# A change to a kernel

A Trainium2 kernel in Tile. Each change is traced through the code before it is run; then its result is given, and at the end why.

## The inputs

From the reference program:

~~~python
D_MODEL = 1024
BATCH = 1
SEQ = 256
DEPTH = 2
MIX_WIDTH = D_MODEL
ATTN_WIDTH = MIX_WIDTH // 2
POOL_WIDTH = MIX_WIDTH - ATTN_WIDTH
HEAD_DIM = 64
N_HEADS = ATTN_WIDTH // HEAD_DIM
N_KV_HEADS = 2
GROUP = N_HEADS // N_KV_HEADS
KV_WIDTH = N_KV_HEADS * HEAD_DIM
WINDOW = 128
BLOCK = 128
ROT_DIM = HEAD_DIM // 4
ROPE_THETA = 500000.0
POOL_WINDOWS = (2, 4, 8, 16)
N_POOL_GROUPS = len(POOL_WINDOWS)
POOL_GROUP_WIDTH = POOL_WIDTH // N_POOL_GROUPS
IN_WIDTH = ATTN_WIDTH + 2 * KV_WIDTH + POOL_WIDTH
D_FF = ((int(np.ceil(8 * D_MODEL / 3)) + 255) // 256) * 256
N_MOD = 6
EPS = 1e-6
NEG_INF = -1e30
MLA_HEADS = 4
MLA_NOPE = 128
MLA_ROPE = 64
MLA_V = 128
MLA_Q_RANK = 384
MLA_KV_RANK = 256
MLA_ROPE_BASE = 10000.0
Q_BLOCK = 128
GLA_HEADS = 4
GLA_DK = 32
GLA_DV = 64
GLA_GATE_RANK = 16
GLA_GATE_NORM = 16.0
GLA_CHUNK = 64
RET_HEADS = 4
RET_DK = 32
RET_DV = 64
RET_CHUNK = 64
RET_ROPE_BASE = 10000.0
D_IN = sum(IN_SIZES)
D_FF_2 = 2816
CONV_W = 3
def setup_inputs(seed=0):
    out = dict(first_inputs(seed))
    for name, value in second_inputs(seed + 1).items():
        if name != "x":
            out[name + "_2"] = value
    return out
def setup_inputs(seed=0):
    import zlib
    import numpy as np
    out = dict(_drawn_inputs(seed))
    spreads = {}
    factors = {'g_pre_mix': 3.156,
     'g_pre_ffn': 2.994,
     'mla_q_norm_2': 8.0,
     'mla_kv_norm_2': 4.106,
     'mla_out_norm_2': 4.298,
     'gla_b_gate_2': 8.0,
     'gla_out_norm_2': 8.0,
     'ret_out_norm_2': 8.0,
     'ffn_norm_2': 4.291,
     'ffn_conv_b_2': 6.21,
     'final_norm_2': 2.802}
    for name, (base, spread) in spreads.items():
        noise = np.random.default_rng([zlib.crc32(name.encode()), seed]).standard_normal(out[name].shape)
        drawn = base * np.exp(spread * noise) if base else spread * noise
        out[name] = __import__('jax').numpy.asarray(drawn.astype(out[name].dtype))
    for name, factor in factors.items():
        out[name] = (out[name] * factor).astype(out[name].dtype)
    return out
~~~

## The kernel

This version passes the check below. Parts that the changes do not touch are left out, as marked.

~~~python
from contextlib import ExitStack
import numpy as np
import concourse.bass as bass
import concourse.tile as tile
from concourse import mybir
from concourse._compat import with_exitstack
F32 = mybir.dt.float32
F32R = mybir.dt.float32r
BF16 = mybir.dt.bfloat16
I32 = mybir.dt.int32
AF = mybir.ActivationFunctionType
ALU = mybir.AluOpType
DBG = None
P = 128
D = 1024
KD = 8
DFF = 2816
NC = DFF // P
# ... lines 19 to 28 stand in the diff
    out["ident"] = np.eye(P, dtype=np.float32)
    bands = np.zeros((3, 4, P, P), np.float64)
    for g, w in enumerate((2, 4, 8, 16)):
        for t in range(2):
# ... lines 33 to 42 left out
    out["invf"] = np.tile(inv.astype(np.float32), (P, 2))
# ... lines 44 to 63 left out
    lm = np.zeros((P, 8, P), np.int32)
    for n, s in enumerate(LEVELS):
        upper = (i & s) != 0
        start = (i // s) * s
        end = start + s
        r = i[:, None]
        tm[:, n] = np.where(
            upper[None], (r >= start[None]) & (r <= i[None]), (r > i[None]) & (r < end[None])
# ... lines 72 to 82 stand in the diff
    nc = tc.nc
    act, dve, pool_e, pe, sp = nc.scalar, nc.vector, nc.gpsimd, nc.tensor, nc.sync
    cpool = ctx.enter_context(tc.tile_pool(name="cpool", bufs=1))
    wraw = ctx.enter_context(tc.tile_pool(name="wraw", bufs=RAW_BUFS))
    wsp = ctx.enter_context(tc.tile_pool(name="wsp", bufs=HI_BUFS))
    work = ctx.enter_context(tc.tile_pool(name="work", bufs=2))
    accp = ctx.enter_context(tc.tile_pool(name="accp", bufs=4, space=bass.MemoryType.PSUM))
    psp = ctx.enter_context(tc.tile_pool(name="psp", bufs=4, space=bass.MemoryType.PSUM))
    def acc_tile():
        return accp.tile([P, 512], F32, tag="acc", name="acc")
    def ps_tile():
        return psp.tile([P, 512], F32, tag="ps", name="ps")
    def stt(out, in0, scalar, in1, op0, op1):
        dve.scalar_tensor_tensor(out=out, in0=in0, scalar=scalar, in1=in1, op0=op0, op1=op1)
    def tt(out, in0, in1, op, eng=None):
        (eng or dve).tensor_tensor(out=out, in0=in0, in1=in1, op=op)
    def copy_act(out, in_, scale=1.0):
        act.activation(out=out, in_=in_, func=AF.Copy, scale=scale)
    def hi_lo(hi, lo, src):
        copy_act(hi, src)
        tt(lo, src, hi.bitcast(F32), ALU.subtract)
    def bcast(ap1d, n):
        return ap1d.rearrange("(o n) -> o n", o=1).to_broadcast([P, n])
    def dbg(name, ap):
        if DBG is not None:
            d = nc.dram_tensor("dbg_" + name, ap.shape, F32, kind="ExternalOutput").ap()
            DBG["dbg_" + name] = 1
            sp.dma_start(out=d, in_=ap)
    ident = cpool.tile([P, P], F32, name="ident")
    sp.dma_start(out=ident, in_=I["ident"])
    x_res = [cpool.tile([P, D], F32, name=f"x{t}") for t in range(2)]
    rows = cpool.tile([20, P], F32, name="rows")
    sp.dma_start(out=rows[0:8], in_=I["c"].rearrange("o (k p) -> (o k) p", p=P))
    sp.dma_start(out=rows[8:16], in_=I["pool_scale"].rearrange("l (k p) -> (l k) p", p=P))
    posi = cpool.tile([2, P], I32, name="posi")
    sp.dma_start(out=posi, in_=I["positions"].rearrange("o (t p) -> (o t) p", p=P))
    for t in range(2):
        sp.dma_start(out=x_res[t], in_=I["x"][0, t * P:(t + 1) * P, :])
    mhalf = cpool.tile([P, 8], F32, name="mhalf")
    pool_e.memset(mhalf, -0.5)
    ones_f = cpool.tile([P, P], F32, name="ones_f")
    pool_e.memset(ones_f, 1.0)
    ones = cpool.tile([P, P], F32R, name="ones")
    pool_e.tensor_copy(ones, ones_f)
    NH = NC // 2
# ... lines 128 to 133 left out
    xT_hi = cpool.tile([P, 2, KD, P], F32R, name="xT_hi")
    xT_lo = cpool.tile([P, 2, KD, P], F32R, name="xT_lo")
    def arena():
        parts = [cpool.tile([P, NH * 256], F32, tag=f"big{n}", name="arena") for n in range(4)]
        used = [0] * 4
        def take(*shape):
            n = int(np.prod(shape))
            w = next(i for i in range(4) if used[i] + n <= NH * 256)
            v = parts[w][:, used[w]:used[w] + n]
            used[w] += n
            if len(shape) == 2:
                v = v.rearrange("p (a b) -> p a b", b=shape[1])
            elif len(shape) == 3:
                v = v.rearrange("p (a b c) -> p a b c", b=shape[1], c=shape[2])
            return v
        return take
    def load_raw(src, a, n):
        raw = wraw.tile([P, CH], F32, tag="raw", name="raw")
        r = raw[:, :a * n].rearrange("p (a n) -> p a n", n=n)
        sp.dma_start(out=r, in_=src)
        return raw, r
    def load_split(src, a, n):
        raw, _ = load_raw(src, a, n)
        hi = wsp.tile([P, CH], F32R, tag="whi", name="whi")
        lo = wsp.tile([P, CH], F32R, tag="wlo", name="wlo")
# ... lines 159 to 162 left out
        pe.matmul(ps, lhsT=xh, rhs=wh, start=first, stop=False)
        pe.matmul(ps, lhsT=xh, rhs=wl, start=False, stop=False)
        pe.matmul(ps, lhsT=xl, rhs=wh, start=False, stop=last)
    def token_product(chunks, operand, done, rate=0):
        ps = {}
        held = {}
        n = len(chunks)
        for step in range(n + LAG):
            for t, j in ((0, step), (1, step - LAG)):
                if not 0 <= j < n:
                    continue
                src, a, width, items = chunks[j]
                if t == 0:
                    fill(int((j + 1) * rate) - int(j * rate))
                    held[j] = load_split(src, a, width)
                wh, wl = held[j]
                for idx, c0, c1, kt, key, first, last in items:
                    if first:
                        ps[t, key] = acc_tile()
                    xh, xl = operand(t, kt)
                    mm3(ps[t, key][:, :c1 - c0], xh, xl, wh[:, idx, c0:c1], wl[:, idx, c0:c1], first, last)
                    if last:
                        done(t, key, ps[t, key])
                if t == 1:
                    held.pop(j)
    def row_chunks(w, order):
        order = list(order)
        out_chunks = []
        for j, k in enumerate(order):
            items = [(0, half * 512, half * 512 + 512, k, half, j == 0, j == len(order) - 1) for half in range(2)]
            out_chunks.append((w[k * P:(k + 1) * P, :].rearrange("(k p) n -> p k n", p=P), 1, D, items))
        return out_chunks
    def col_chunks(w, blocks):
        out_chunks = []
        for key, c0, c1 in blocks:
            n = c1 - c0
            per = 4 if n <= 256 else 2
            for k0 in range(0, KD, per):
                src = w[k0 * P:(k0 + per) * P, c0:c1].rearrange("(k p) n -> p k n", p=P)
# ... lines 202 to 205 left out
    def fill(n):
        for _ in range(min(n, len(filler))):
            filler.pop(0)()
    x_operand = lambda t, kt: (xT_hi[:, t, kt, :], xT_lo[:, t, kt, :])
    def g_operand(g):
        return lambda t, kt: tuple(a[:, t * P:(t + 1) * P] for a in g_at(g, kt))
    def square_sum(src, n, acc):
        sq = work.tile([P, 512], BF16, tag="sq", name="sq", bufs=1)
        act.activation(out=sq[:, :n], in_=src, func=AF.Square, accum_out=acc)
# ... lines 215 to 227 stand in the diff
    def head_rstd(sq, heads, d):
        ss = work.tile([P, 8], F32, tag="hss", name="hss")
        dve.tensor_reduce(out=ss[:, :heads], in_=sq, axis=mybir.AxisListType.X, op=ALU.add)
        dve.tensor_scalar(out=ss[:, :heads], in0=ss[:, :heads], scalar1=1.0 / d, scalar2=EPS,
# ... lines 232 to 235 left out
    def to_xT(t, k0, src):
        ps = ps_tile()
        n = src.shape[-1] // P
        for k in range(n):
            pe.transpose(ps[:, k * P:(k + 1) * P], src[:, k * P:(k + 1) * P], ident)
        v = ps[:, :n * P].rearrange("p (k q) -> p k q", q=P)
# ... lines 242 to 255 stand in the diff
    act.activation(out=colT[:, :8], in_=ps[:, :8], func=AF.Silu)
    dve.tensor_copy(colT[:, 8:16], ps[:, 8:16])
# ... lines 258 to 282 stand in the diff
                              scalar2=None, op0=ALU.mult)
        magic = 1.5 * 2.0 ** 23
        dve.tensor_scalar(out=n, in0=ang, scalar1=float(1 / (2 * np.pi)), scalar2=magic, op0=ALU.mult, op1=ALU.add)
        dve.tensor_scalar(out=n, in0=n, scalar1=magic, scalar2=None, op0=ALU.subtract)
# ... lines 287 to 300 left out
        tt(c, c, m, ALU.add)
        dve.tensor_scalar(out=c, in0=c, scalar1=pi, scalar2=-pi, op0=ALU.min, op1=ALU.max)
        v = lambda a: a.rearrange("p (t f) -> p t f", t=2)
        act.activation(out=sn[:, :, 8:16], in_=v(ang), func=AF.Sin)
# ... lines 305 to 368 stand in the diff
        b = scr[:, heads:2 * heads, :]
        tt(a, dst[:, :, 0:16], cs[:, t:t + 1, :].to_broadcast(shape), ALU.mult)
        half = [P, heads, 8]
# ... lines 372 to 391 stand in the diff
            dbg(f"hT1_{l}_{t}", xT_hi[:, t].bitcast(F32))
        take = arena()
        prob1, probT1, prob0, probT0 = take(8, 256), take(2, 8, P), take(8, P), take(1, 8, P)
# ... lines 395 to 426 left out
        def on_q(t, ps):
# ... lines 428 to 481 left out
            def values():
                p4 = ps_tile()
                for h in range(8):
                    e = h // 4
                    for kb in range(nk):
                        pe.matmul(p4[64 * (h % 2):64 * (h % 2) + 64, (h // 2) * P:(h // 2) * P + P],
                                  lhsT=vz[kb if t else 0][:, 64 * e:64 * e + 64], rhs=probT[t][:, kb, h, :],
                                  start=kb == 0, stop=kb == nk - 1)
                hi_lo(xT_hi[:, t, 0:4, :], xT_lo[:, t, 0:4, :], p4.rearrange("p (k q) -> p k q", q=P))
# ... lines 491 to 496 left out
                      x_operand, on_proj, 2.4 if l == 0 else 1)
        for t in range(2):
            dbg(f"mT1_{l}_{t}", xT_hi[:, t].bitcast(F32))
# ... lines 500 to 534 stand in the diff
            cols = slice(c * P, c * P + P)
            ws = [load_split(w[:, cols].rearrange("(k p) n -> p k n", p=P), KD, P) for w in (wa, wb)]
            ps = acc_tile()
            for half, (wh, wl) in enumerate(ws):
                o = ps[:, half * 256:half * 256 + 256]
                for k in range(KD):
                    pe.matmul(o, lhsT=wh[:, k, :], rhs=xT_hi[:, :, k, :], start=k == 0, stop=False)
                    pe.matmul(o, lhsT=wh[:, k, :], rhs=xT_lo[:, :, k, :], start=False, stop=False)
# ... lines 543 to 632 stand in the diff
        def on_cq(t, ps):
            qnT, qrT = qnT_[t], qrT_[t]
            norm_cols(ps[:, :384], 384, qn, cz)
# ... lines 636 to 643 left out
                              start=k == 0, stop=k == 2)
            copy_act(qnT.rearrange("p k q -> p (k q)"), p3)
            p4 = ps_tile()
# ... lines 647 to 653 stand in the diff
            ct = rope_t[:, 0:1, tok].to_broadcast([P, 2, P])
            sn_ = rope_t[:, 1:2, tok].to_broadcast([P, 2, P])
            tt(qrT, pv[:, 0], ct, ALU.mult)
            tt(rt, pv[:, 1], sn_, ALU.mult)
            tt(qrT, qrT, rt, ALU.add)
        def on_ckv(t, ps):
# ... lines 660 to 680 left out
            p4 = ps_tile()
            for k in range(2):
                pe.matmul(p4, lhsT=ckT[:, k, :], rhs=ukh[:, k, :, 128:256], start=k == 0, stop=k == 1)
            dve.tensor_copy(vv[t], p4)
# ... lines 685 to 690 stand in the diff
            mx = work.tile([P, 4], F32, tag="mmx", name="mmx")
            sm = work.tile([P, 4], F32, tag="msm", name="msm")
            rd = work.tile([P, 4], F32, tag="mrd", name="mrd")
# ... lines 694 to 703 left out
            for b in range(2):
# ... lines 705 to 708 left out
                for n in range(2):
                    m = 2 * b + n
                    act.activation(out=mp[:, m, :w], in_=sv[:, n, :], func=AF.Exp, bias=mx[:, m:m + 1], scale=sc,
                                   accum_out=sm[:, m:m + 1])
# ... lines 713 to 725 left out
            hv = lambda a: a.rearrange("p (h d) -> p h d", h=4)
            up = lambda a: a.rearrange("p (h o) -> p h o", o=1).to_broadcast([P, 4, P])
# ... lines 728 to 732 left out
            r = head_rstd(hv(sq), 4, 128)
            tt(hv(o), hv(o), up(r), ALU.mult)
            tt(o, o, mon, ALU.mult)
# ... lines 736 to 742 stand in the diff
                pe.transpose(p2[:, n * P:n * P + P], gz[:, n * P:n * P + P], ident)
            copy_act(gT[:, 0, :], p2[:, 0:P], 32.0 ** -0.5)
# ... lines 745 to 751 stand in the diff
            pe.transpose(p2[0:16, 0:P], lrz, ident)
            pool_e.memset(lrT[0:17, :], 1.0)
            dve.tensor_copy(lrT[0:16, :], p2[0:16, 0:P])
# ... lines 755 to 757 left out
            act.activation(out=la[:, 0], in_=gk, func=AF.Abs)
            act.activation(out=la[:, 1], in_=la[:, 0], func=AF.Exp, scale=-1.0)
            act.activation(out=la[:, 1], in_=la[:, 1], func=AF.Ln, bias=1.0)
# ... lines 761 to 810 stand in the diff
            for h in range(4):
                c = slice(64 * h, 64 * h + 64)
                q = slice(h * P, h * P + P)
                if t:
                    pe.matmul(o[:, c], lhsT=sX[:, q], rhs=v[0][:, c], start=True, stop=False)
                pe.matmul(o[:, c], lhsT=sA[:, q], rhs=v[t][:, c], start=t == 0, stop=True)
        def on_rqkv(t, ps):
# ... lines 818 to 831 left out
            for kb in range(1 + t):
                for h in range(4):
                    rows_ = slice(32 * h, 32 * h + 32)
                    pe.matmul(p3[h][:, kb * P:kb * P + P], lhsT=rT[t - kb][rows_, 1, :], rhs=rT[t][rows_, 0, :],
                              start=True, stop=True)
# ... lines 837 to 868 stand in the diff
                    nxt(t)
            return done
# ... lines 871 to 901 stand in the diff
        'gla_b_gate_2', 'gla_out_norm_2', 'ret_out_norm_2', 'w_out_2', 'ffn_norm_2', 'ffn_w_up_2', 'ffn_conv_w_2',
        'ffn_conv_b_2', 'ffn_w_down_2', 'final_norm_2']
def kernel(**inputs):
# ... lines 905 to 908 left out
    values = {name: np.ascontiguousarray(inputs[name]) for name in _INS}
# ... lines 910 to 918 left out
~~~

## The check

Each version is built for the chip and then run in the instruction-level simulator with its race detector on. The run must end, and the outputs must be finite and agree with the reference within bounds. A version can fail by a data race, a semaphore race, a deadlock, NaN or inf, wrong values, a read of memory that it has not written, or a refusal by the build. The simulator fills memory that was never written with NaN and refuses most reads of bytes that still belong to an earlier tile. Tile gives a tile its slot at its first write; tiles of one tag take their slots in the order in which the code first writes them, while other ready work may be reordered; a deadlock over slots is found when the kernel is built.

## Change 1, to the kernel above

~~~diff
--- before.py
+++ after.py
@@ -19,10 +19,11 @@
 EPS = 1e-6
 NEG = -1e30
 LEVELS = (64, 32, 16, 8, 4, 2, 1)
-RAW_BUFS = 5
+RAW_BUFS = 4
 HI_BUFS = 5
 CH = 1024
 LAG = 3
+ON_PE = {(0, 1)}
 def _const_arrays():
     i = np.arange(P)
     out = {}
@@ -72,11 +73,11 @@
         )
         x = i[:, None] ^ i[None, :]
         lm[:, n] = (x >= s) & (x < 2 * s) & (diff > 0)
-    lm[:, 7] = np.eye(P)
     tm[:, 7] = i[:, None] > i[None]
     tm[:, 8] = i[:, None] <= i[None]
     out["tmat"] = (tm / 16.0).astype(np.float32)
-    out["lmask"] = lm
+    up = np.stack([(i & s_) != 0 for s_ in LEVELS])
+    out["lmask"] = np.ascontiguousarray(np.stack([lm[:, n, up[n]] for n in range(7)], 1))
     return out
 @with_exitstack
 def two_blocks_kernel(ctx: ExitStack, tc: tile.TileContext, I: dict, out: bass.AP):
@@ -215,13 +216,12 @@
     def rstd_of(parts, n, tag="rs"):
         ss = work.tile([P, 2], F32, tag=tag + "s", name="ss")
         for h, src in enumerate(parts):
-            square_sum(src, src.shape[-1], ss[:, h:h + 1])
+            sq = work.tile([P, 512], BF16, tag="sq", name="sq", bufs=1)
+            act.activation(out=sq[:, :src.shape[-1]], in_=src, func=AF.Square, scale=float(n ** -0.5),
+                           accum_out=ss[:, h:h + 1])
         ve = work.tile([P, 1], F32, tag=tag + "v", name="ve")
-        if len(parts) == 2:
-            tt(ve, ss[:, 0:1], ss[:, 1:2], ALU.add)
-            dve.tensor_scalar(out=ve, in0=ve, scalar1=1.0 / n, scalar2=EPS, op0=ALU.mult, op1=ALU.add)
-        else:
-            dve.tensor_scalar(out=ve, in0=ss[:, 0:1], scalar1=1.0 / n, scalar2=EPS, op0=ALU.mult, op1=ALU.add)
+        more = dict(scalar2=ss[:, 1:2], op1=ALU.add) if len(parts) == 2 else dict(scalar2=None)
+        pool_e.tensor_scalar(out=ve, in0=ss[:, 0:1], scalar1=EPS, op0=ALU.add, **more)
         r = work.tile([P, 1], F32, tag=tag + "r", name="rs")
         tt(r, ve, mhalf[:, 0:1], ALU.pow, pool_e)
         return r
@@ -242,14 +242,26 @@
         hi_lo(xT_hi[:, t, k0:k0 + n, :], xT_lo[:, t, k0:k0 + n, :], v)
     def norm_in(t, gain, shift=None):
         x = x_res[t]
-        r = rstd_of([x[:, :512], x[:, 512:]], D)
+        xs = []
         for h in range(2):
             s = slice(h * 512, h * 512 + 512)
-            y = work.tile([P, 512], F32, tag="hn", name="hn")
-            stt(y, x[:, s], r, gain[:, s], ALU.mult, ALU.mult)
+            y = work.tile([P, 512], F32, tag="hn", name="hn", bufs=4)
+            tt(y, x[:, s], gain[:, s], ALU.mult)
+            xs.append(y)
+        r = rstd_of([x[:, :512], x[:, 512:]], D)
+        dg = work.tile([P, P], F32, tag="dg", name="dg")
+        dve.tensor_scalar(out=dg, in0=ident, scalar1=r, scalar2=None, op0=ALU.mult)
+        for h in range(2):
+            ps = ps_tile()
             if shift is not None:
-                tt(y, y, shift[:, s], ALU.add)
-            to_xT(t, 4 * h, y)
+                for k in range(4):
+                    pe.matmul(ps[:, k * P:k * P + P], lhsT=shift[0:1, (4 * h + k) * P:(4 * h + k + 1) * P],
+                              rhs=ones_f[0:1, :], start=True, stop=False)
+            for k in range(4):
+                pe.matmul(ps[:, k * P:k * P + P], lhsT=xs[h][:, k * P:k * P + P], rhs=dg,
+                          start=shift is None, stop=True)
+            v = ps.rearrange("p (k q) -> p k q", q=P)
+            hi_lo(xT_hi[:, t, 4 * h:4 * h + 4, :], xT_lo[:, t, 4 * h:4 * h + 4, :], v)
     ps = ps_tile()
     pe.transpose(ps[:, :16], rows[:16, :], ident[:16, :16])
     colT = cpool.tile([P, 16], F32, name="colT")
@@ -258,25 +270,31 @@
     masks = cpool.tile([P, 256], BF16, name="masks")
     identb = cpool.tile([P, P], BF16, name="identb")
     dve.tensor_copy(identb, ident)
-    b1 = ExitStack()
-    b1p = b1.enter_context(tc.tile_pool(name="b1p", bufs=1))
-    mask_f = b1p.tile([P, 256], F32, name="mask_f")
-    sp.dma_start(out=mask_f, in_=I["masks"])
-    dve.tensor_copy(masks, mask_f)
-    bands = b1p.tile([P, 3, 4, P], F32, name="bands")
-    cs = b1p.tile([P, 2, 16], F32, name="cs")
-    sn = b1p.tile([P, 2, 16], F32, name="sn")
+    def slot(tag, n=D, dtype=F32, bufs=1):
+        return cpool.tile([P, n], dtype, tag=tag, name=tag, bufs=bufs)
+    def split3(v, b, c):
+        return v.rearrange("p (a b c) -> p a b c", b=b, c=c)
+    def split2(v, b):
+        return v.rearrange("p (a b) -> p a b", b=b)
+    tables = slot("s_tab", 1536)
+    bands = split3(tables, 4, P)
+    cs = cpool.tile([P, 2, 16], F32, name="cs")
+    sn = cpool.tile([P, 2, 16], F32, name="sn")
+    c_rep = slot("s_crep")
     def block1_tables():
         sp.dma_start(out=bands, in_=I["bands"])
-        invf = b1p.tile([P, 2, 8], F32, name="invf")
+        mask_f = slot("s_mhl", 1024)[:, :256]
+        sp.dma_start(out=mask_f, in_=I["masks"])
+        dve.tensor_copy(masks, mask_f)
+        invf = cpool.tile([P, 2, 8], F32, name="invf")
         sp.dma_start(out=invf, in_=I["invf"].rearrange("p (t f) -> p t f", t=2))
-        posf = b1p.tile([2, P], F32, name="posf")
+        posf = cpool.tile([2, P], F32, name="posf")
         dve.tensor_copy(posf, posi)
         ps = ps_tile()
         pe.transpose(ps[:, :2], posf, ident[:2, :2])
-        pos = b1p.tile([P, 2], F32, name="pos")
+        pos = cpool.tile([P, 2], F32, name="pos")
         dve.tensor_copy(pos, ps[:, :2])
-        W = b1p.tile([P, 6, 16], F32, name="ropew")
+        W = cpool.tile([P, 6, 16], F32, name="ropew")
         ang, n, nh, nl, c, m = (W[:, j] for j in range(6))
         for t in range(2):
             dve.tensor_scalar(out=ang[:, 8 * t:8 * t + 8], in0=invf[:, t], scalar1=pos[:, t:t + 1],
@@ -305,64 +323,69 @@
         act.activation(out=cs[:, :, 0:8], in_=v(c), func=AF.Sin)
         dve.tensor_scalar(out=sn[:, :, 0:8], in0=sn[:, :, 8:16], scalar1=-1.0, scalar2=None, op0=ALU.mult)
         dve.tensor_copy(cs[:, :, 8:16], cs[:, :, 0:8])
-    def modulation(l, s, finish):
-        box = []
-        steps = []
+    def modulation(l, s, finish, on_pe):
+        box = {}
         def begin():
-            acc = b1p.tile([P, D], F32, tag="macc", name="macc", bufs=2)
-            box.append(acc)
-            pool_e.memset(acc, 0.0)
-            sp.dma_start(out=acc[0:1, :], in_=I["ada_b"][l:l + 1, s * D:(s + 1) * D])
+            if on_pe:
+                box["ps"] = [acc_tile() for h in range(2)]
+                box["b"] = slot("s_acc")
+                sp.dma_start(out=box["b"][0:1, :], in_=I["ada_b"][l:l + 1, s * D:(s + 1) * D])
+                for h in range(2):
+                    pe.matmul(box["ps"][h], lhsT=ones_f[0:1, :], rhs=box["b"][0:1, h * 512:h * 512 + 512],
+                              start=True, stop=False)
+            else:
+                box["acc"] = slot("s_acc")
+                pool_e.memset(box["acc"], 0.0)
+                sp.dma_start(out=box["acc"][0:1, :], in_=I["ada_b"][l:l + 1, s * D:(s + 1) * D])
         def mac(k):
             src = I["ada_w"][l, k * P:(k + 1) * P, s * D:(s + 1) * D]
             _, r = load_raw(src.rearrange("(k p) n -> p k n", p=P), 1, D)
-            stt(box[0], r[:, 0, :], colT[:, k:k + 1], box[0], ALU.mult, ALU.add)
+            if on_pe:
+                for h in range(2):
+                    pe.matmul(box["ps"][h], lhsT=c_rep[:, k * P:k * P + P], rhs=r[:, 0, h * 512:h * 512 + 512],
+                              start=False, stop=k == KD - 1)
+            else:
+                stt(box["acc"], r[:, 0, :], colT[:, k:k + 1], box["acc"], ALU.mult, ALU.add)
         def end():
-            hi = b1p.tile([P, D], F32R, tag="mhi", name="mhi")
-            lo = b1p.tile([P, D], F32R, tag="mlo", name="mlo")
-            hi_lo(hi, lo, box[0])
             for h in range(2):
                 c = slice(h * 512, h * 512 + 512)
+                if on_pe:
+                    finish(c, box["ps"][h])
+                    continue
+                both = slot("s_mhl", 1024, F32R)
+                hi, lo = both[:, :512], both[:, 512:]
+                hi_lo(hi, lo, box["acc"][:, c])
                 ps = ps_tile()
-                pe.matmul(ps, lhsT=ones, rhs=hi[:, c], start=True, stop=False)
-                pe.matmul(ps, lhsT=ones, rhs=lo[:, c], start=False, stop=True)
+                pe.matmul(ps, lhsT=ones, rhs=hi, start=True, stop=False)
+                pe.matmul(ps, lhsT=ones, rhs=lo, start=False, stop=True)
                 finish(c, ps)
-        for k in range(KD):
-            steps.append(lambda k=k: ((begin() if k == 0 else None), mac(k), (end() if k == KD - 1 else None)))
-        return steps
+        return [lambda k=k: ((begin() if k == 0 else None), mac(k), (end() if k == KD - 1 else None))
+                for k in range(KD)]
     mods = {}
     def mod_tile(l, s, tag):
         if (l, s) not in mods:
-            mods[l, s] = b1p.tile([P, D], F32, tag=tag, name=tag, bufs=2)
+            mods[l, s] = slot(tag, bufs=2)
         return mods[l, s]
-    def mod_shift(l, s):
-        return modulation(l, s, lambda c, ps: copy_act(mod_tile(l, s, "ada_s")[:, c], ps))
-    def mod_gain(l, s, g, tag, plus):
+    def mod_shift(l, s, on_pe):
+        return modulation(l, s, lambda c, ps: copy_act(mod_tile(l, s, "s_shift")[0:1, c], ps[0:1, :]), on_pe)
+    def mod_gain(l, s, g, tag, plus, on_pe):
         gb = []
         def finish(c, ps):
             if not gb:
-                gb.append(b1p.tile([P, D], F32, tag="gb", name="gb"))
+                gb.append(slot("s_gb"))
                 sp.dma_start(out=gb[0], in_=bcast(g[l], D))
             stt(mod_tile(l, s, tag)[:, c], ps, plus, gb[0][:, c], ALU.add, ALU.mult)
-        return modulation(l, s, finish)
+        return modulation(l, s, finish, on_pe)
     def mod_steps(l, s):
+        on_pe = (l, s) in ON_PE
         if s in (0, 3):
-            return mod_shift(l, s)
-        g, tag, plus = {1: ("g_pre_mix", "ada_a", 1.0), 4: ("g_pre_ffn", "ada_a", 1.0),
-                        2: ("g_post_mix", "ada_g", 0.0), 5: ("g_post_ffn", "ada_g", 0.0)}[s]
-        return mod_gain(l, s, I[g], tag, plus)
+            return mod_shift(l, s, on_pe)
+        g, tag, plus = {1: ("g_pre_mix", "s_gain", 1.0), 4: ("g_pre_ffn", "s_gain", 1.0),
+                        2: ("g_post_mix", "s_gate", 0.0), 5: ("g_post_ffn", "s_gate", 0.0)}[s]
+        return mod_gain(l, s, I[g], tag, plus, on_pe)
     def plan(*sections):
         for l, s in sections:
             filler.extend(mod_steps(l, s))
-    def residual(t, ps, half, rstd=None, gain=None):
-        s = slice(half * 512, half * 512 + 512)
-        x = x_res[t][:, s]
-        if rstd is None:
-            tt(x, ps, x, ALU.add)
-            return
-        m = work.tile([P, 512], F32, tag="hn", name="rm")
-        stt(m, ps, rstd, gain[:, s], ALU.mult, ALU.mult)
-        tt(x, x, m, ALU.add)
     def rotate(dst, scr, heads, t):
         shape = [P, heads, 16]
         a = scr[:, 0:heads, :]
@@ -372,20 +395,44 @@
         tt(b[:, :, 0:8], dst[:, :, 8:16], sn[:, t:t + 1, 0:8].to_broadcast(half), ALU.mult)
         tt(b[:, :, 8:16], dst[:, :, 0:8], sn[:, t:t + 1, 8:16].to_broadcast(half), ALU.mult)
         tt(dst[:, :, 0:16], a, b, ALU.add)
-    def block1_layer(l):
+    def finish(l, gain, nxt):
+        got = {}
+        def done(t, key, ps):
+            got[t, key] = ps
+            if (t, 1 - key) not in got:
+                return
+            scaled = []
+            for h in range(2):
+                s = slice(h * 512, h * 512 + 512)
+                y = work.tile([P, 512], F32, tag="hn", name="rm", bufs=4)
+                tt(y, got[t, h], gain[:, s], ALU.mult)
+                scaled.append(y)
+            r = rstd_of([got[t, 0], got[t, 1]], D)
+            for h in range(2):
+                x = x_res[t][:, h * 512:h * 512 + 512]
+                stt(x, scaled[h], r, x, ALU.mult, ALU.add)
+            dbg(f"b1_{l}_{'ff' if nxt is None else 'mix'}_{t}", x_res[t])
+            if nxt:
+                nxt(t)
+        return done
+    def mix1(l):
         if l == 0:
-            plan((0, 0), (0, 1))
-            fill(16)
+            for k in range(KD):
+                act.activation(out=c_rep[:, k * P:k * P + P], in_=ones_f, func=AF.Copy, scale=colT[:, k:k + 1])
+            first = [mod_steps(0, 0), mod_steps(0, 1)]
+            for k in range(KD):
+                first[0][k]()
+                first[1][k]()
             block1_tables()
             plan((0, 2), (0, 3), (0, 4))
         else:
             plan((1, 3), (1, 4))
         a_m, s_m = mods[l, 1], mods[l, 0]
-        b_in = b1p.tile([P, 1280], F32, tag="b_in", name="b_in")
+        b_in = slot("s_bias", 1280)
         sp.dma_start(out=b_in, in_=bcast(I["b_in"][l], 1280))
-        sink = b1p.tile([P, 8], F32, tag="sink", name="sink")
+        sink = cpool.tile([P, 8], F32, tag="sink", name="sink")
         sp.dma_start(out=sink, in_=bcast(I["sinks"][l], 8))
-        pw = b1p.tile([P, 4, P], F32, tag="pw", name="pw")
+        pw = split2(slot("s_pw", 512), P)
         sp.dma_start(out=pw, in_=I["pool_w"][l].rearrange("g c d -> c g d"))
         for t in range(2):
             norm_in(t, a_m, s_m)
@@ -500,35 +547,23 @@
             dbg(f"qz1_{l}_{t}", qz[t])
         fill(len(filler))
         g_m, a_f, s_f = mods[l, 2], mods[l, 4], mods[l, 3]
-        def finish(gain, nxt):
-            got = {}
-            def done(t, key, ps):
-                got[t, key] = ps
-                if (t, 1 - key) not in got:
-                    return
-                r = rstd_of([got[t, 0], got[t, 1]], D)
-                for h in range(2):
-                    residual(t, got[t, h], h, r, gain)
-                dbg(f"b1_{l}_{'ff' if nxt is None else 'mix'}_{t}", x_res[t])
-                if nxt:
-                    nxt(t)
-            return done
         token_product(row_chunks(I["w_out"][l], (4, 5, 6, 7, 0, 1, 2, 3)), x_operand,
-                      finish(g_m, lambda t: norm_in(t, a_f, s_f)))
+                      finish(l, g_m, lambda t: norm_in(t, a_f, s_f)))
+    def ffn1(l):
         if l == 0:
             plan((0, 5), (1, 0), (1, 1), (1, 2))
         else:
             plan((1, 5))
         gt = g_tiles()
         def gate(c, ps):
-            s = work.tile([P, 256], F32, tag="sg", name="sg")
+            s = work.tile([P, 512], F32, tag="hn", name="sg", bufs=4)[:, :256]
             act.activation(out=s, in_=ps[:, 0:256], func=AF.Silu)
-            g = work.tile([P, 256], F32, tag="gr", name="gr")
+            g = work.tile([P, 512], F32, tag="hn", name="gr", bufs=4)[:, :256]
             tt(g, ps[:, 256:512], s, ALU.mult)
             hi_lo(*g_at(gt, c), g)
         wide_product(I["w_gate"][l], I["w_up"][l], gate)
         fill(8)
-        token_product(row_chunks(I["w_down"][l], range(NC)), g_operand(gt), finish(mods[l, 5], None), 0.5)
+        token_product(row_chunks(I["w_down"][l], range(NC)), g_operand(gt), finish(l, mods[l, 5], None), 0.5)
         fill(len(filler))
     def wide_product(wa, wb, gate):
         for c in range(NC):
@@ -543,90 +578,88 @@
                     pe.matmul(o, lhsT=wl[:, k, :], rhs=xT_hi[:, :, k, :], start=False, stop=k == KD - 1)
             gate(c, ps)
             fill(1)
-    for l in range(2):
-        block1_layer(l)
-    b1.close()
-    b2p = ctx.enter_context(tc.tile_pool(name="b2p", bufs=1))
-    rope_t = b2p.tile([P, 2, 256], F32, name="rope_t")
-    sp.dma_start(out=rope_t, in_=I["rope_t"].rearrange("p (c t) -> p c t", c=2))
-    rope_k = b2p.tile([P, 2, 192], F32, name="rope_k")
-    sp.dma_start(out=rope_k, in_=I["rope_k"])
-    decay = b2p.tile([P, 2, 4, P], F32, name="decay")
-    sp.dma_start(out=decay, in_=I["decay"])
-    tmat = b2p.tile([P, 9, P], F32, name="tmat")
-    sp.dma_start(out=tmat, in_=I["tmat"])
-    lmask = b2p.tile([P, 8, P], I32, name="lmask")
-    sp.dma_start(out=lmask, in_=I["lmask"])
-    def gain_tile(src, n, tag, pool=None):
-        g = (pool or b2p).tile([P, n], F32, tag=tag, name=tag)
-        sp.dma_start(out=g, in_=bcast(src, n))
+    mix1(0)
+    ffn1(0)
+    mix1(1)
+    decay = split3(slot("s_gain", bufs=2), 4, P)
+    s_rope = slot("s_gain", bufs=2)
+    rope_t = split2(s_rope[:, :512], 256)
+    rope_k = split2(s_rope[:, 512:896], 192)
+    t_low = split2(slot("s_shift", bufs=2), P)
+    s_out = slot("s_shift", bufs=2)
+    s_misc = slot("s_bias", 1280)
+    lmask = slot("s_lmask", 448, I32)
+    t_high = split2(cpool.tile([P, P], F32, tag="s_thigh", name="t_high"), P)
+    s_tab = slot("s_tab", 1536)
+    def block2_tables():
+        sp.dma_start(out=t_low, in_=I["tmat"][:, 0:8, :])
+        sp.dma_start(out=t_high, in_=I["tmat"][:, 8:9, :])
+        sp.dma_start(out=split2(lmask, 64), in_=I["lmask"])
+        sp.dma_start(out=rope_t, in_=I["rope_t"].rearrange("p (c t) -> p c t", c=2))
+        sp.dma_start(out=rope_k, in_=I["rope_k"])
+        sp.dma_start(out=decay, in_=I["decay"])
+    gw, crow, ccol = s_tab[0:17, 0:128], s_tab[0:88, 128:256], s_tab[:, 256:344]
+    vg = [s_tab[:, 344 + 256 * t:600 + 256 * t] for t in range(2)]
+    vr = [s_tab[:, 856 + 256 * t:1112 + 256 * t] for t in range(2)]
+    lrT = s_tab[:, 1368:1496]
+    qn, kvn = s_misc[:, 0:384], s_misc[:, 384:640]
+    rT = [split2(s_misc[:, 640 + 256 * t:896 + 256 * t], P) for t in range(2)]
+    k128 = s_misc[:, 1152:1280]
+    mon, grn = s_out[:, :512], s_out[:, 512:]
+    def gain_tile(src):
+        g = cpool.tile([P, D], F32, tag="gain", name="gain")
+        sp.dma_start(out=g, in_=bcast(src, D))
         return g
-    def block2_layer(l):
-        an = gain_tile(I["attn_norm_2"][l], D, "gain", cpool)
-        qn = gain_tile(I["mla_q_norm_2"][l], 384, "qn")
-        kvn = gain_tile(I["mla_kv_norm_2"][l], 256, "kvn")
-        mon = gain_tile(I["mla_out_norm_2"][l], 512, "mon")
-        grn = b2p.tile([P, 512], F32, tag="grn", name="grn")
+    def small_params(l):
+        sp.dma_start(out=gw[0:16, :], in_=I["gla_w_gate_2"][l])
+        sp.dma_start(out=gw[16:17, :], in_=I["gla_b_gate_2"][l:l + 1, :])
+        sp.dma_start(out=qn, in_=bcast(I["mla_q_norm_2"][l], 384))
+        sp.dma_start(out=kvn, in_=bcast(I["mla_kv_norm_2"][l], 256))
+        sp.dma_start(out=mon, in_=bcast(I["mla_out_norm_2"][l], 512))
         sp.dma_start(out=grn[:, 0:256], in_=bcast(I["gla_out_norm_2"][l], 256))
         sp.dma_start(out=grn[:, 256:512], in_=bcast(I["ret_out_norm_2"][l], 256))
-        gw = b2p.tile([17, P], F32, tag="gw", name="gw")
-        sp.dma_start(out=gw[0:16, :], in_=I["gla_w_gate_2"][l])
-        sp.dma_start(out=gw[16:17, :], in_=I["gla_b_gate_2"][l:l + 1, :])
-        crow = b2p.tile([88, P], F32, tag="crow", name="crow")
         sp.dma_start(out=crow[0:66, :], in_=I["ffn_conv_w_2"][l].rearrange("w (c p) -> (w c) p", p=P))
         sp.dma_start(out=crow[66:88, :], in_=I["ffn_conv_b_2"][l].rearrange("(c p) -> c p", p=P))
+    block2_tables()
+    small_params(0)
+    an = gain_tile(I["attn_norm_2"][0])
+    ffn1(1)
+    slots = [slot("s_gate", bufs=2), slot("s_gate", bufs=2), slot("s_gb"), slot("s_acc"), slot("s_mhl"),
+             slot("s_crep"), slot("s_pw", 512), slot("s_x1"), slot("s_x2")]
+    q_l, k_l = slots[0:3:2], slots[1:4:2]
+    ya = [slots[4][:, 512 * t:512 * t + 512] for t in range(2)]
+    yb = [slots[5][:, 512 * t:512 * t + 512] for t in range(2)]
+    sgl = split2(slots[6], 256)
+    sA, sX = slots[7][:, :512], slots[7][:, 512:]
+    sq, la = slots[8][:, :512], split2(slots[8][:, 512:896], P)
+    def block2_layer(l, an):
         ps = ps_tile()
         pe.transpose(ps[:, :88], crow, ident[:88, :88])
-        ccol = b2p.tile([P, 88], F32, tag="ccol", name="ccol")
         copy_act(ccol, ps[:, :88])
         take = arena()
-        uqn = take(3, 4, P)
-        uqr = take(2, 3, 256)
-        ukv = take(2, 1024)
+        ukv, uqn = take(2, 1024), take(3, 4, P)
+        uqr = [take(3, 256), take(3, 256)]
         wq = I["mla_w_uq_2"][l].rearrange("(k p) (h c) -> p k h c", p=P, h=4)
         for k in range(3):
             sp.dma_start(out=uqn[:, k], in_=wq[:, k, :, 0:128])
-            sp.dma_start(out=uqr[:, 0, k].rearrange("p (h c) -> p h c", h=4), in_=wq[:, k, :, 128:192])
+            sp.dma_start(out=uqr[0][:, k].rearrange("p (h c) -> p h c", h=4), in_=wq[:, k, :, 128:192])
         sp.dma_start(out=ukv, in_=I["mla_w_ukv_2"][l].rearrange("(k p) n -> p k n", p=P))
-        halves = lambda n: uqr[:, n].rearrange("p k (h c) -> p (k h) c", h=4)
+        halves = lambda n: uqr[n].rearrange("p k (h c) -> p (k h) c", h=4)
         pool_e.tensor_copy(halves(1)[:, :, 0:32], halves(0)[:, :, 32:64])
         pool_e.tensor_copy(halves(1)[:, :, 32:64], halves(0)[:, :, 0:32])
         for t in range(2):
             norm_in(t, an)
-        cqT = take(3, P)
-        ckT = take(2, P)
-        cz = take(384)
+        fn = gain_tile(I["ffn_norm_2"][l])
+        knT, qnT_ = [take(4, P), take(4, P)], [take(4, P), take(4, P)]
+        vv = [take(512), take(512)]
+        qrT_, gT_ = [take(2, P), take(2, P)], [take(2, P), take(2, P)]
+        cqT, cz, ckT, gz = take(3, P), take(384), take(2, P), take(256)
+        both = take(512)
+        rt, kr = split2(both[:, :256], P), split2(both[:, 256:], 64)
+        rr = both.rearrange("p (n h d) -> p n h d", n=2, h=8)
         krT = [take(P), take(P)]
-        knT = [take(4, P), take(4, P)]
-        vv = [take(512), take(512)]
-        qnT_ = [take(4, P), take(4, P)]
-        qrT_ = [take(2, P), take(2, P)]
-        rt = take(2, P)
-        kr = take(4, 64)
-        tmp = lambda tag, *shape: b2p.tile([P, *shape], F32, tag=tag, name=tag)
-        mp = tmp("mp", 4, 256)
-        mpT = tmp("mpT", 2, 4, P)
-        q_l = mp.rearrange("p a b -> p (a b)").rearrange("p (a b) -> p a b", b=P)
-        k_l = mpT.rearrange("p k h q -> p (k h) q")
-        ya = [tmp(f"ya{t}", 512) for t in range(2)]
-        yb = tmp("yb", 512)
-        gz = tmp("gz", 256)
-        vg = [tmp(f"vg{t}", 256) for t in range(2)]
-        vr = [tmp(f"vr{t}", 256) for t in range(2)]
-        sgl = tmp("sgl", 2, 256)
-        lrT = tmp("lrT", P)
-        gT_ = [tmp(f"gT{t}", 2, P) for t in range(2)]
-        k128 = tmp("k128", P)
-        rT = [tmp(f"rT{t}", 2, P) for t in range(2)]
-        sA = tmp("sA", 512)
-        sX = tmp("sX", 512)
-        sq = tmp("sq2", 512)
-        la = tmp("la", 3, P)
-        rr = tmp("rr", 2, 8, 32)
-        sg2 = tmp("sg2", 512)
-        fE = q_l
-        gps = {}
         deferred = {}
+        qk = {}
         def norm_cols(ps, n, gain, dst):
             r = rstd_of([ps], n, "rb")
             stt(dst, ps, r, gain, ALU.mult, ALU.mult)
@@ -647,7 +680,7 @@
             for n in range(4):
                 for k in range(3):
                     pair = slice(P * (n % 2), P * (n % 2) + P)
-                    w = uqr[:, n // 2, k, pair]
+                    w = uqr[n // 2][:, k, pair]
                     pe.matmul(p4[:, n * P:n * P + P], lhsT=w, rhs=cqT[:, k, :], start=k == 0, stop=k == 2)
             pv = p4.rearrange("p (s h q) -> p s h q", s=2, q=P)
             tok = slice(t * P, t * P + P)
@@ -685,6 +718,8 @@
             mla(t)
         def mla(t):
             qnT, qrT = qnT_[t], qrT_[t]
+            mp = split2(q_l[t], 256)
+            mpT = split3(k_l[t], 4, P)
             nk = 1 + t
             w = nk * P
             sc = 192.0 ** -0.5
@@ -736,7 +771,13 @@
             deferred[t] = lambda: to_xT(t, 0, o)
         def on_gqkv(t, ps):
             gT = gT_[t]
-            copy_act(gz[:, :256], ps[:, :256])
+            copy_act(gz, ps[:, :256])
+            qk[t] = work.tile([P, 4], F32, tag="qk", name="qk")
+            prod = la[:, 0]
+            tt(prod, gz[:, 0:128], gz[:, 128:256], ALU.mult)
+            dve.tensor_reduce(out=qk[t], in_=prod.rearrange("p (h d) -> p h d", h=4), axis=mybir.AxisListType.X,
+                              op=ALU.add)
+            dve.tensor_scalar(out=qk[t], in0=qk[t], scalar1=float(32.0 ** -0.5), scalar2=None, op0=ALU.mult)
             dve.tensor_copy(vg[t], ps[:, 256:512])
             p2 = ps_tile()
             for n in range(2):
@@ -745,7 +786,10 @@
             copy_act(gT[:, 1, :], p2[:, P:2 * P])
         def on_gg(t, ps):
             gT = gT_[t]
+            fl = split2(q_l[t], P)
+            kl = split2(k_l[t], P)
             act.activation(out=sgl[:, t], in_=ps[:, 16:272], func=AF.Silu)
+            tt(sgl[:, t], sgl[:, t], grn[:, 0:256], ALU.mult)
             lrz = work.tile([P, 16], F32, tag="lrz", name="lrz")
             dve.tensor_copy(lrz, ps[:, 0:16])
             p2 = ps_tile()
@@ -761,50 +805,40 @@
             stt(la[:, 2], gk, 0.0, la[:, 1], ALU.min, ALU.subtract)
             for half in range(2):
                 p4 = ps_tile()
-                if half == 0:
-                    pe.matmul(p4, lhsT=la[:, 2], rhs=tmat[:, 0:4, :], start=True, stop=True)
+                if half == 0 or t == 0:
+                    pe.matmul(p4, lhsT=la[:, 2], rhs=t_low[:, 4 * half:4 * half + 4, :], start=True, stop=True)
                 else:
-                    pe.matmul(p4[:, 0:384], lhsT=la[:, 2], rhs=tmat[:, 4:7, :], start=True, stop=True)
-                    pe.matmul(p4[:, 384:512], lhsT=la[:, 2], rhs=tmat[:, 7 + t, :], start=True, stop=True)
-                act.activation(out=fE[:, 4 * half:4 * half + 4, :].rearrange("p a b -> p (a b)"), in_=p4, func=AF.Exp)
-            ks = k_l[:, 0:7, :]
-            nq = 8 if t else 7
-            tt(ks, fE[:, :7, :], gT[:, 1:2, :].to_broadcast([P, 7, P]), ALU.mult)
+                    pe.matmul(p4[:, 0:384], lhsT=la[:, 2], rhs=t_low[:, 4:7, :], start=True, stop=True)
+                    pe.matmul(p4[:, 384:512], lhsT=la[:, 2], rhs=t_high[:, 0, :], start=True, stop=True)
+                act.activation(out=q_l[t][:, 512 * half:512 * half + 512], in_=p4, func=AF.Exp)
+            nq = 7 + t
+            tt(kl[:, :7, :], fl[:, :7, :], gT[:, 1:2, :].to_broadcast([P, 7, P]), ALU.mult)
             if t == 0:
-                tt(k128, fE[:, 7, :], gT[:, 1, :], ALU.mult)
-            tt(q_l[:, :nq, :], fE[:, :nq, :], gT[:, 0:1, :].to_broadcast([P, nq, P]), ALU.mult)
-            pool_e.memset(sA, 0.0)
-            for group in range(2):
-                p5 = [ps_tile() for h in range(4)]
-                for lev in range(4 * group, 4 * group + 4):
-                    for h in range(4):
-                        rows_ = slice(32 * h, 32 * h + 32)
-                        kk = ks[rows_, lev, :] if lev < 7 else gT[rows_, 1, :]
-                        qq = q_l[rows_, lev, :] if lev < 7 else gT[rows_, 0, :]
-                        c = (lev % 4) * P
-                        if lev < 7:
-                            pe.matmul(p5[h][:, c:c + 64], lhsT=kk, rhs=upper(qq, lev), start=True, stop=True)
-                        else:
-                            pe.matmul(p5[h][:, c:c + P], lhsT=kk, rhs=qq, start=True, stop=True)
+                tt(k128, fl[:, 7, :], gT[:, 1, :], ALU.mult)
+            tt(fl[:, :nq, :], fl[:, :nq, :], gT[:, 0:1, :].to_broadcast([P, nq, P]), ALU.mult)
+            p5 = [ps_tile() for h in range(4)]
+            for lev in range(7):
                 for h in range(4):
-                    for lev in range(4 * group, 4 * group + 4):
-                        c = (lev % 4) * P
-                        a = sA[:, h * P:h * P + P]
-                        if lev < 7:
-                            b = LEVELS[lev]
-                            dve.copy_predicated(upper(a, lev), upper(lmask[:, lev, :], lev),
-                                                p5[h][:, c:c + 64].rearrange("p (n s) -> p n s", s=b))
-                        else:
-                            dve.copy_predicated(a, lmask[:, lev, :], p5[h][:, c:c + P])
+                    rows_ = slice(32 * h, 32 * h + 32)
+                    pe.matmul(p5[h][:, 64 * lev:64 * lev + 64], lhsT=kl[rows_, lev, :],
+                              rhs=upper(fl[rows_, lev, :], lev), start=True, stop=True)
+            for h in range(4):
+                a = sA[:, h * P:h * P + P]
+                dve.tensor_scalar(out=a, in0=ident, scalar1=qk[t][:, h:h + 1], scalar2=None, op0=ALU.mult)
+                for lev in range(7):
+                    m = lambda v: v.rearrange("p (n s) -> p n s", s=LEVELS[lev])
+                    dve.copy_predicated(upper(a, lev), m(lmask[:, 64 * lev:64 * lev + 64]),
+                                        m(p5[h][:, 64 * lev:64 * lev + 64]))
             if t:
                 p6 = [ps_tile() for h in range(4)]
                 for h in range(4):
                     rows_ = slice(32 * h, 32 * h + 32)
-                    pe.matmul(p6[h][:, 0:P], lhsT=k128[rows_, :], rhs=q_l[rows_, 7, :], start=True, stop=True)
+                    pe.matmul(p6[h][:, 0:P], lhsT=k128[rows_, :], rhs=fl[rows_, 7, :], start=True, stop=True)
                 for h in range(4):
                     copy_act(sX[:, h * P:h * P + P], p6[h][:, 0:P])
-            gps[t] = ps_tile()
-            values(gps[t][:, 0:256], t, vg)
+            p7 = ps_tile()
+            values(p7[:, 0:256], t, vg)
+            copy_act(yb[t][:, 0:256], p7[:, 0:256])
         def upper(a, lev):
             return a.rearrange("p (n u s) -> p n u s", u=2, s=LEVELS[lev])[:, :, 1, :]
         def values(o, t, v):
@@ -837,32 +871,35 @@
             for h in range(4):
                 for kb in range(1 + t):
                     tt((sA, sX)[kb][:, h * P:h * P + P], p3[h][:, kb * P:kb * P + P], decay[:, kb, h], ALU.mult)
-            values(gps[t][:, 256:512], t, vr)
+            p5 = ps_tile()
+            values(p5[:, 0:256], t, vr)
+            copy_act(yb[t][:, 256:512], p5[:, 0:256])
         def on_rg(t, ps):
-            act.activation(out=sg2[:, 256:512], in_=ps[:, 0:256], func=AF.Silu)
-            tt(sg2[:, 256:512], sg2[:, 256:512], grn[:, 256:512], ALU.mult)
-            tt(sg2[:, 0:256], sgl[:, t], grn[:, 0:256], ALU.mult)
-            o = yb
+            sg = gz
+            act.activation(out=sg, in_=ps[:, 0:256], func=AF.Silu)
+            tt(sg, sg, grn[:, 256:512], ALU.mult)
+            o = yb[t]
             hv = lambda a: a.rearrange("p (h d) -> p h d", h=8)
-            act.activation(out=sq, in_=gps[t], func=AF.Square)
+            act.activation(out=sq, in_=o, func=AF.Square)
             r = head_rstd(hv(sq), 8, 64)
-            tt(hv(o), hv(gps[t]), r.rearrange("p (h o) -> p h o", o=1).to_broadcast([P, 8, 64]), ALU.mult)
-            tt(o, o, sg2, ALU.mult)
+            tt(hv(o), hv(o), r.rearrange("p (h o) -> p h o", o=1).to_broadcast([P, 8, 64]), ALU.mult)
+            tt(o[:, 0:256], o[:, 0:256], sgl[:, t], ALU.mult)
+            tt(o[:, 256:512], o[:, 256:512], sg, ALU.mult)
             to_xT(t, 4, o)
         table = {"cq": on_cq, "ckv": on_ckv, "gqkv": on_gqkv, "gg": on_gg, "rqkv": on_rqkv, "rg": on_rg}
         def on_proj(t, key, ps):
             if key == "rg":
                 deferred[t]()
             table[key](t, ps)
-        blocks = (("cq", 0, 384), ("ckv", 384, 704), ("gqkv", 704, 1216), ("gg", 1216, 1488),
+        blocks = (("gqkv", 704, 1216), ("gg", 1216, 1488), ("cq", 0, 384), ("ckv", 384, 704),
                   ("rqkv", 1488, 2000), ("rg", 2000, 2256))
         token_product(col_chunks(I["w_in_2"][l], blocks), x_operand, on_proj)
         for t in range(2):
             dbg(f"mT2_{l}_{t}", xT_hi[:, t].bitcast(F32))
-        fn = gain_tile(I["ffn_norm_2"][l], D, "gain", cpool)
         def finish(nm, nxt):
             def done(t, key, ps):
-                residual(t, ps, key)
+                x = x_res[t][:, key * 512:key * 512 + 512]
+                tt(x, ps, x, ALU.add)
                 if key == 1:
                     dbg(f"b2_{l}_{nm}_{t}", x_res[t])
                 if key == 1 and nxt:
@@ -871,31 +908,39 @@
         token_product(row_chunks(I["w_out_2"][l], range(KD)), x_operand, finish('mix', lambda t: norm_in(t, fn)))
         gt = g_tiles()
         def gate(c, ps):
-            r = work.tile([P, 256], F32, tag="sg", name="cr")
+            r = work.tile([P, 512], F32, tag="hn", name="cr", bufs=4)[:, :256]
             w = lambda n: ccol[:, n * NC + c:n * NC + c + 1]
             act.activation(out=r, in_=ps[:, 0:256], func=AF.Identity, scale=w(2), bias=w(3))
             stt(r[:, 1:], ps[:, 0:255], w(1), r[:, 1:], ALU.mult, ALU.add)
             stt(r[:, 2:], ps[:, 0:254], w(0), r[:, 2:], ALU.mult, ALU.add)
             act.activation(out=r, in_=r, func=AF.Silu)
-            g = work.tile([P, 256], F32, tag="gr", name="gr")
+            g = work.tile([P, 512], F32, tag="hn", name="gr", bufs=4)[:, :256]
             tt(g, ps[:, 256:512], r, ALU.mult)
             hi_lo(*g_at(gt, c), g)
         up = I["ffn_w_up_2"][l]
         wide_product(up[:, :DFF], up[:, DFF:], gate)
-        fin = None
-        if l == 1:
-            fin = gain_tile(I["final_norm_2"], D, "gain", cpool)
+        nxt = gain_tile(I["final_norm_2"] if l == 1 else I["attn_norm_2"][1])
+        if l == 0:
+            small_params(1)
         def last(t):
+            scaled = []
+            for h in range(2):
+                s = slice(h * 512, h * 512 + 512)
+                y = work.tile([P, 512], F32, tag="hn", name="on", bufs=4)
+                tt(y, x_res[t][:, s], nxt[:, s], ALU.mult)
+                scaled.append(y)
             r = rstd_of([x_res[t][:, :512], x_res[t][:, 512:]], D)
             for h in range(2):
-                s = slice(h * 512, h * 512 + 512)
-                o = work.tile([P, 512], F32, tag="hn", name="on")
-                stt(o, x_res[t][:, s], r, fin[:, s], ALU.mult, ALU.mult)
-                sp.dma_start(out=out[0, t * P:(t + 1) * P, s], in_=o)
+                if h:
+                    dve.tensor_scalar(out=scaled[h], in0=scaled[h], scalar1=r, scalar2=None, op0=ALU.mult)
+                else:
+                    copy_act(scaled[h], scaled[h], r)
+                sp.dma_start(out=out[0, t * P:(t + 1) * P, h * 512:h * 512 + 512], in_=scaled[h])
         token_product(row_chunks(I["ffn_w_down_2"][l], range(NC)), g_operand(gt),
                       finish('ff', last if l == 1 else None))
+        return nxt
     for l in range(2):
-        block2_layer(l)
+        an = block2_layer(l, an)
 _INS = ['x', 'c', 'positions', 'ada_w', 'ada_b', 'w_in', 'b_in', 'sinks', 'pool_w', 'pool_scale', 'w_out', 'w_gate',
         'w_up', 'w_down', 'g_pre_mix', 'g_post_mix', 'g_pre_ffn', 'g_post_ffn', 'attn_norm_2', 'w_in_2',
         'mla_q_norm_2', 'mla_w_uq_2', 'mla_kv_norm_2', 'mla_w_ukv_2', 'mla_out_norm_2', 'gla_w_gate_2',
~~~

### Trace

1. Hunks in order.
 - Constants: `RAW_BUFS` 5→4, `ON_PE = {(0, 1)}`; `lmask` becomes a packed [P,7,64].
 - `rstd_of`: Square takes scale n^-0.5; the sum moves to `pool_e.tensor_scalar`.
 - `norm_in`: gain first, diagonal `dg`, shift by a K=1 matmul; tag "hn" gets 4 bufs.
 - Pool b1p goes; `slot(tag)` allocates from cpool with bufs=1 by default; tags s_tab, s_crep, s_mhl, s_acc, s_shift, s_gain, s_gate, s_gb, s_bias.
 - `modulation`: a PE variant with two `acc` PSUM tiles and a bias row in tag s_acc.
 - `mix1(0)` runs sections (0,0) and (0,1) interleaved.
 - Block 2: b2p goes; most of its tables reuse block 1's tags; arena takes are reordered; GLA diagonal by `qk`; `blocks` reordered.

2. `lmask`. For each level `up[n]` marks 64 of 128 columns, so `lm[:, n, up[n]]` is [128,64] and the stack on axis 1 is [128,7,64]. The tile has 448 int32 columns, and `split2(lmask, 64)` is [P,7,64]. `upper(a, lev)` is [P, 64/s, s], and `m` gives the same shape. The diagonal formerly at level 7 is now `ident * qk`. The shapes agree.

3. `rstd_of`. Square of x·n^-0.5 summed gives sum/n; for one part, `scalar2=None`, `op0=add` of EPS; for two, the second sum is a [P,1] pointer scalar. All operands are SBUF fp32, so GpSimd's lack of a PSUM path is not touched. The source parts may be PSUM, but ScalarE reads those. The arithmetic matches the old form.

4. `norm_in`. `xs[h]` slice [tokens, 128] as lhsT with rhs=`dg` gives x·gain transposed and scaled by r per token. With a shift, `shift[0:1, ...]` as lhsT and `ones_f[0:1, :]` as rhs adds a per-row value. Is the shift's row written? `copy_act(mod_tile(l, s, "s_shift")[0:1, c], ps[0:1, :])` writes exactly row 0. In one bank, the four start=True matmuls precede the four accumulating ones. A suspicion: does the fourth start clear the bits of the first three, so that accumulation overwrites? The Trainium skill's PSUM page says a `first_mm` matmul clears the written bits over the whole 2 KiB bank on the quadrants it writes, and a later matmul without it overwrites where a bit is clear. Here k=0,1,2 are started, then k=3 starts and clears the bits of columns 0–383; the xs matmuls at k=0,1,2 with start=False would then overwrite and lose the shift. That is a candidate for wrong values, provided that `start` maps straight to `first_mm`. It is ranked in the last step.

5. Arena in block 2, four parts of 2816. ukv 2048 goes to part 0; uqn 1536 to part 1; uqr[0] 768 fills part 0 to 2816; uqr[1] takes part 1 to 2304; knT[0] fills it to 2816. Part 2 takes knT[1], two qnT and two vv for 2560, then qrT_[0] to 2816. Part 3: 256+512+384+384+256+256+512+256 = 2816. All fits exactly, so `next(...)` always finds a part.

6. Tags shared across blocks. s_gain with two slots holds (0,1), (0,4), (1,1), (1,4), then s_rope and decay; their writes come after `mix1(1)`, the last reader of (1,1) and (1,4). s_gate's `slots[0]` and `slots[1]` are first written after `ffn1(1)`, past (1,5)'s last read. s_bias and s_tab are likewise written after `mix1(1)`. The order holds.

7. s_acc, one slot. In `mix1(0)`:
 `first = [mod_steps(0, 0), mod_steps(0, 1)]`, then per k `first[0][k]()` and `first[1][k]()`.
 (0,0) is not in `ON_PE`: its `begin` at k=0 does `box["acc"] = slot("s_acc")` and memsets it. That tile, A, is read and written by `stt(box["acc"], ...)` at k=0..7 and read by `hi_lo` in `end()` at k=7.
 (0,1) is in `ON_PE`: its `begin` at k=0, directly after, does `box["b"] = slot("s_acc")` and a DMA into row 0. That tile, B, has the same tag, with `bufs=1`. Its first write needs the slot, which A gives up only after all its accessors, those at k=7 included.
 The question is whether A can finish without B.

8. What waits for B. `pe.matmul(box["ps"][h], lhsT=ones_f[0:1, :], rhs=box["b"][0:1, ...], start=True)` reads B. The matmuls of `mac(k)` for (0,1), start=False, write the same PSUM tile after it, so they wait too. Each holds a raw tile: `load_raw` uses tag "raw" in `wraw`, with `RAW_BUFS = 4`. First writes of that tag occur in code order: A0, B0, A1, B1, A2, B2, A3, B3, A4, ...

9. Run by hand.
 - A0, B0, A1, B1 take four slots. A0 and A1 are consumed by `stt` and freed; B0 and B1 stay.
 - A2 and B2 take the two free slots. A2 is consumed and freed; B2 stays.
 - A3 takes that slot, is consumed and freed; B3 takes it.
 - A4 needs a slot: all four hold B0, B1, B2, B3.
 B0 is freed only by its matmul, which waits for the bias matmul, which waits for tile B, which waits for tile A's release, which waits for `stt` at k=4..7, whose first needs raw A4. The circle is closed. Reordering other ready work cannot help, because raw tiles are first written in code order. With five slots it would close one trip later, so `RAW_BUFS` is not the deciding cause.

10. Could another line free it? `box["acc"]` and `box["b"]` are separate tiles, and neither names another tag; `ON_PE` does contain (0,1); the loop calls the steps directly, not through `fill`. Nothing breaks the circle.

11. Remaining places. The `on_pe` finish reads `box["ps"][h]` from VectorE with `gb` in SBUF, one PSUM input, legal. `gz` serves `on_gqkv` and then `on_rg`; tracked reads order those. `qk[t]` comes from `work` with two slots, one per t. SBUF use grows in cpool and shrinks elsewhere, but tiles in left-out lines prevent a full sum.

12. Weighing. Step 4's bank-wide clear would matter, but only in a kernel that runs. The slot circle of steps 7–9 is met on every schedule and while building, in the first section of the kernel. The forecast is a deadlock over slots s_acc and raw.

Verdict before the run: it deadlocks (chance of passing: 4 in 100).

### Result

The version deadlocked.

~~~text
DeadlockException: Deadlock detected!
Tile s_acc_120 (needed by I-121, InstDMACopy from kernel.py::332) is waiting for a slot of tag 's_acc' (without tag= or offset=, a tile's tag is its name) of pool 'cpool' (bufs=1); all of that tag's slots are held by s_acc_112.
Tile s_tab_4119 (needed by I-6325, InstMemset from kernel.py::797) is waiting for a slot of tag 's_tab' (without tag= or offset=, a tile's tag is its name) of pool 'cpool' (bufs=1); all of that tag's slots are held by s_tab_100.
Tile raw_149 (needed by I-150, InstDMACopy from kernel.py::154) is waiting for a slot of tag 'raw' (without tag= or offset=, a tile's tag is its name) of pool 'wraw' (bufs=4); all of that tag's slots are held by raw_124, raw_131, raw_138, raw_145.
Tile s_gb_410 (needed by I-411, InstDMACopy from kernel.py::376) is waiting for a slot of tag 's_gb' (without tag= or offset=, a tile's tag is its name) of pool 'cpool' (bufs=1); all of that tag's slots are held by s_gb_192.
Tile s_bias_3236 (needed by I-3237, InstDMACopy from kernel.py::432) is waiting for a slot of tag 's_bias' (without tag= or offset=, a tile's tag is its name) of pool 'cpool' (bufs=1); all of that tag's slots are held by s_bias_234.
Tile sink_3238 (needed by I-3239, InstDMACopy from kernel.py::434) is waiting for a slot of tag 'sink' (without tag= or offset=, a tile's tag is its name) of pool 'cpool' (bufs=1); all of that tag's slots are held by sink_236.
Tile s_pw_3240 (needed by I-3241, InstDMACopy from kernel.py::436) is waiting for a slot of tag 's_pw' (without tag= or offset=, a tile's tag is its name) of pool 'cpool' (bufs=1); all of that tag's slots are held by s_pw_238.
Tile gain_6172 (needed by I-6173, InstDMACopy from kernel.py::611) is waiting for a slot of tag 'gain' (without tag= or offset=, a tile's tag is its name) of pool 'cpool' (bufs=1); all of that tag's slots are held by gain_4135.
[cut]
~~~

## Trying a fix

Steps 7–9 found it: s_acc_112 is (0,0)'s accumulator, s_acc_120 (I-121) is (0,1)'s bias row, and raw_124, raw_131, raw_138, raw_145 block raw_149. The bias needs another free tag. Step 4's start flags are a separate slip, mended by finishing each column group in turn. The message is cut.

~~~diff
--- before.py
+++ after.py
@@ -254,9 +254,8 @@
         for h in range(2):
             ps = ps_tile()
-            if shift is not None:
-                for k in range(4):
+            for k in range(4):
+                if shift is not None:
                     pe.matmul(ps[:, k * P:k * P + P], lhsT=shift[0:1, (4 * h + k) * P:(4 * h + k + 1) * P],
                               rhs=ones_f[0:1, :], start=True, stop=False)
-            for k in range(4):
                 pe.matmul(ps[:, k * P:k * P + P], lhsT=xs[h][:, k * P:k * P + P], rhs=dg,
                           start=shift is None, stop=True)
@@ -329,5 +328,5 @@
             if on_pe:
                 box["ps"] = [acc_tile() for h in range(2)]
-                box["b"] = slot("s_acc")
+                box["b"] = slot("s_gb")
                 sp.dma_start(out=box["b"][0:1, :], in_=I["ada_b"][l:l + 1, s * D:(s + 1) * D])
                 for h in range(2):
~~~

The bias row takes the unused `s_gb` slot and gives it up after two matmuls, before `finish` writes the gain there, so the (0,1) raw tiles are freed. No space is added. Each shift is now added to before the next start clears the bank's bits. What remains is risk from parts never yet run: block 2's shared tags, and SBUF use with left-out lines. Chance of passing: 76 in 100.

The patched version passed the check.

The run confirms that the two edits together pass, though the patched version was not run on a chip. The `s_gb` edit cures the deadlock without another slot. The `norm_in` edit was not tested alone, so no run proves its need. What is given up is an overlap: the shift matmuls of k=1 to 3 now stand behind products that wait for `dg`, and the gain's DMA into `s_gb` waits for the bias matmuls.

## Why change 1 failed

The deciding rule comes from what the check says of Tile and from the message: a tile waits for its tag's slot until the holder's last access, and tiles of one tag are first written in code order. Before the change, `macc` had two slots, no section had a separate bias row, and `fill(16)` ran the sections one after the other.

On a chip. The build stops while the instructions are being ordered, so no program exists and nothing reaches a chip.

The trace in hindsight. The forecast was right. Steps 7 to 9 decided it, and the message confirms them. Recounted, five `raw` slots would only move the block to k=5, as step 9 says.

Step 4's candidate, the bank-wide clear by the start at k=3 before the other columns accumulate, was not run in the failing version, because the build stopped first. The patched version avoids it by finishing each column range before the next start, so its pass does not show what the old order would have given. Step 11 left the SBUF total open for left-out lines; the patched version adds no slot and passes, so the total fits.

To carry over. When two sections are interleaved step by step, check each tag with too few slots for both, which one section holds until a later step and the other needs at an earlier one, and count which shared staging slots the blocked section keeps.
